# A change to a kernel

A Trainium2 kernel in raw Bass. Each change is traced through the code before it is run; then its result is given, and at the end why.

## The inputs

From the reference program:

~~~python
D_MODEL = 1024
BATCH = 1
SEQ = 256
DEPTH = 2
N_MIXERS = 2
ROPE_THETA = 500000.0
ROT_DIM = 16
Q_BLOCK = 128
NORM_EPS = 1e-6
NEG_INF = -1e30
DA_HEAD_DIM = 64
DA_V_DIM = 2 * DA_HEAD_DIM
DA_HEADS = D_MODEL // DA_V_DIM
NSA_HEAD_DIM = 64
NSA_HEADS = D_MODEL // NSA_HEAD_DIM
NSA_KV_GROUPS = 2
NSA_HEADS_PER_GROUP = NSA_HEADS // NSA_KV_GROUPS
NSA_CMP_BLOCK = 32
NSA_CMP_STRIDE = 16
NSA_CMP_HIDDEN = 4 * NSA_HEAD_DIM
NSA_SEL_BLOCK = 64
NSA_TOP_N = 16
NSA_WINDOW = 512
NSA_FORCE = 1e4
NSA_IN_DIM = NSA_HEADS * NSA_HEAD_DIM + 6 * NSA_KV_GROUPS * NSA_HEAD_DIM + 3 * NSA_HEADS
MOE_GROUPS = 4
MOE_EXPERTS_PER_GROUP = 8
MOE_EXPERTS = MOE_GROUPS * MOE_EXPERTS_PER_GROUP
MOE_TOP_K = 2
MOE_HIDDEN = D_MODEL // 4
N_MEM = 256
MLSTM_HEADS = 4
MLSTM_HEAD_DIM = D_MODEL // 16
MLSTM_WIDTH = MLSTM_HEADS * MLSTM_HEAD_DIM
MLSTM_CHUNK = 64
MLSTM_CONV = 4
CONF_CHANNELS = D_MODEL // 4
CONF_KERNEL = 31
FOX_HEADS = 8
FOX_HEAD_DIM = D_MODEL // 16
FOX_BLOCK = 128
def setup_inputs(seed=0):
    out = dict(first_inputs(seed))
    for name, value in second_inputs(seed + 1).items():
        if name != "x":
            out[name + "_2"] = value
    return out
def setup_inputs(seed=0):
    import zlib
    import numpy as np
    out = dict(_drawn_inputs(seed))
    spreads = {}
    factors = {'nsa_cmp_pos': 4.171,
     'nsa_cmp_b1': 8.0,
     'moe_b_group': 4.867,
     'moe_b_expert': 2.715,
     'mlstm_conv_b_2': 3.1,
     'mlstm_b_i_2': 64.0,
     'conf_ln_w_2': 3.873,
     'conf_ln_b_2': 2.941,
     'norm_xattn_w_2': 4.175,
     'norm_mem_w_2': 3.564,
     'norm_final_w_2': 8.416,
     'norm_ffn_w_2': 3.726}
    for name, (base, spread) in spreads.items():
        noise = np.random.default_rng([zlib.crc32(name.encode()), seed]).standard_normal(out[name].shape)
        drawn = base * np.exp(spread * noise) if base else spread * noise
        out[name] = __import__('jax').numpy.asarray(drawn.astype(out[name].dtype))
    for name, factor in factors.items():
        out[name] = (out[name] * factor).astype(out[name].dtype)
    return out
~~~

## The kernel

This version passes the check below. Parts that the changes do not touch are left out, as marked.

~~~python
import math
from contextlib import ExitStack
import numpy as np
import concourse.bass as bass
from concourse import mybir
P = 128
D = 1024
T = 256
KC = D // P
NTILE = 256
HID = 256
NEG = -1e30
# ... lines 13 to 20 left out
LEAD = 10
FIXED = 3
TMAX = 18
NENT = 4 * (TMAX + 1)
M2 = FF2 // HID
TAIL = 6
# ... lines 27 to 32 stand in the diff
          "a1": [(4, j - 2, j + 1) for j in range(8)] + [(5, j + 8, j + 1) for j in range(8)]}
ADA_ROUTE = {"normed": (0, 3), "tokens": (3, 5), "counts": (5, 7), "gathered": (7, 8)}
F32 = mybir.dt.float32
I32 = mybir.dt.int32
ALU = mybir.AluOpType
ACT = mybir.ActivationFunctionType
AX = mybir.AxisListType
ROW_TILES = [
    [("ada_b", 96), ("c", 8), ("cmp_b1", 4), ("subln", 1)],
    [("norm_g", 32), ("final_g", 8), ("norm_mix", 16), ("norm_x", 16), ("norm_mem", 16),
     ("norm_ffn", 16), ("norm_final", 8)],
# ... lines 44 to 48 left out
for _t, _rows in enumerate(ROW_TILES):
# ... lines 50 to 53 left out
CONSTS = [("ident", P), ("mean_d", P), ("invfreq", 1), ("eps", 1), ("halfpi", 1), ("mean_128", P), ("mean_64", P),
# ... lines 55 to 147 left out
def build(nc, t):
    ctx = ExitStack()
    with ctx:
# ... lines 151 to 153 left out
        def S(name):
            if name not in sems:
                sems[name] = ctx.enter_context(nc.semaphore(name))
            return sems[name]
# ... lines 158 to 161 left out
        X = sb("X", [P, KC, T])
        H = sb("H", [P, KC, T])
        MEM = sb("MEM", [P, KC, T])
        BIG = sb("BIG", [P, 4 * KC, T])
        Q = BIG[:, 0:KC, :]
        K = BIG[:, KC:2 * KC, :]
        V = BIG[:, 2 * KC:3 * KC, :].rearrange("p (s c) t -> p s (c t)", s=2)
        O = BIG[:, 3 * KC:4 * KC, :]
        OTOK = O.rearrange("p (s c) t -> p s (c t)", s=2)
        YTOK = Q.rearrange("p (s c) t -> p s (c t)", s=2)
        flat = BIG[:, :, :].rearrange("p c t -> p (c t)")
        HTOK = flat[:, 0:2048].rearrange("p (s d) -> p s d", s=2)
        HG4 = flat[:, 2048:3072].rearrange("p (k n) -> p k n", k=KC)
        PICK4 = flat[:, 3072:3328].rearrange("p (s i n) -> p s i n", s=2, i=4)
        PICKW4 = flat[:, 3328:3584].rearrange("p (s i n) -> p s i n", s=2, i=4)
        PUT4 = flat[:, 3584:3840]
        YTK4 = flat[:, 3840:4864]
        SIL4 = flat[:, 4864:5120]
# ... lines 180 to 184 left out
        COUNT, SIZE, EXIST, BS, TOT, CUM, RANK, N3, HALVES, MM, M2X, C1, C2 = (
            few(i, n) for i, n in enumerate((1, 4, 4, 8, 8, 8, 8, 1, 16, 1, 1, 1, 1)))
# ... lines 187 to 198 left out
        SQ = sb("SQ", [P, KC, T])
# ... lines 200 to 208 left out
        RS = sb("RS", [P, 2, T])
# ... lines 210 to 243 left out
        PSB = [ctx.enter_context(nc.psum_tensor(f"B{i}", [P, 512], F32)) for i in range(8)]
# ... lines 245 to 251 left out
        def con(name, n=None, rows=P):
            a = CAT[name]
            return CON[0:rows, a:a + (n or dict(CONSTS)[name])]
        def col(name, i=0):
            return COLS[:, COL[name] + i:COL[name] + i + 1]
        ident = con("ident")
        def two(ap):
            return ap.rearrange("p (s t) -> p s t", s=2)
# ... lines 260 to 263 left out
        def pair(**kw):
            j = dict(kind="std", scale=0.125, mask=causal, keys=[128, 256], rows=[128, 128], turns=(0, 1),
# ... lines 266 to 296 left out
        def x_pairs():
            return [pair(q=[Q[:, h, :] for h in hs], k=[K[:, h, :] for h in hs], mask=nomask, keys=[256, 256], dv=128,
                         scale=128 ** -0.5, parts=(0, 0), outs=list(hs),
# ... lines 300 to 332 left out
        def cols8(name, l=0):
            return COLS[:, COL[name] + l * KC:COL[name] + l * KC + KC]
# ... lines 335 to 344 left out
        def nth(tag):
            return ORDER.index(tag) + 1
        def filled(tag):
            return KC * (FILLED.index(tag) + 1)
# ... lines 349 to 388 left out
        def _(sp):
            for i in range(4):
                n = sum(k for _, k in ROW_TILES[i])
                sp.dma_start(SQ[0:n, i, 0:P], t[f"rows{i}"]).then_inc(S("rows_in"), 16)
            sp.dma_start(CON[:, 0:NFIRST], t["consts"][:, 0:NFIRST]).then_inc(S("con_in"), 16)
            sp.dma_start(BIG[:, 16:24, :].rearrange("p (s c) t -> p s (c t)", s=2),
                         t["x"].rearrange("(s p) d -> p s d", p=P)).then_inc(S("x_in"), 16)
            def wait_free(holder):
# ... lines 397 to 399 left out
                if kind == "static":
                    sp.wait_ge(S("a_used"), n + 1)
            def load_unit(name, i, src):
# ... lines 403 to 406 left out
                sp.dma_start(W[:, slot, 0:width], src).then_inc(S(f"a_in{slot}"), 16)
# ... lines 408 to 411 left out
            def load_item(tag, w, u, src):
                n = UNITS[tag]
                if u >= NWIDE:
                    sp.wait_ge(S(f"f_used_{tag}"), w * n + (u - NWIDE + 1))
# ... lines 416 to 421 left out
                else:
                    last = max(k for k in range(n) if k % NWIDE == u)
                    sp.wait_ge(S(f"f_used_{tag}"), (w - 1) * n + (last + 1))
                sp.dma_start(unit(u), src).then_inc(landed(0, u)[0], 16)
            def wait_lent(tag, u):
                if tag == "m2" and u == "mem":
                    sp.wait_ge(S("a_used"), AT["x_k1", NTILES["x_k1"] - 1] + 1)
                elif tag == "m2" and u == "pre":
                    sp.wait_ge(S("scores"), BEFORE["fx1"][0] + len(ATTENDED["fx1"]))
                elif u in ("low", "high"):
                    a = {"m0": "a0", "m1": "a1", "m2": "xt1"}[tag]
                    sp.wait_ge(S("mixed"), BEFORE[a][0] + len(ATTENDED[a]))
                elif u == "sq":
                    sp.wait_ge(S("normed"), filled(tag))
                elif u == "h":
                    sp.wait_ge(S("htok_mm"), 4 * NTH[tag] + 4)
            def load_part(tag, w, part, sources):
                first = isinstance(w, int) and 3 * w + part < NCYC
                if not isinstance(w, int):
                    sp.wait_ge(S(f"f_used_{tag}"), w * 9 + (3 * part - 6))
                elif not first:
                    sp.wait_ge(S(f"f_used_{tag}"), 9 * w + 3 * part - 3 * NCYC + 3)
                units = units3(tag, w, part)
                for j, src in sources.items():
# ... lines 446 to 451 left out
                    sp.dma_start(units[j], src).then_inc(landed3(tag, w, part)[0], 16)
            def load_triple(tag, w, src):
                at = w * 3
                firsts = {j: sp.value_load(FIRST[0:1, at + j:at + j + 1] if isinstance(w, int) else FIRST[0:1, bass.ds(at + j, 1)],
# ... lines 456 to 458 left out
            def load_triples(tag, src):
# ... lines 460 to 462 left out
                sp.wait_ge(S("plan"), NTH[tag] + 1)
                for w in range(FIXED, LEAD):
                    load_triple(tag, w, src)
                triples = sp.value_load(ITEMS[0:1, 0:1], min_val=LEAD + 1, max_val=TMAX)
                with sp.Fori(LEAD, triples) as w:
                    load_triple(tag, w, src)
                if tag == "m1":
                    sp.dma_start(OTOK, t["mem"].rearrange("(s p) d -> p s d", p=P)).then_inc(S("x_in"), 16)
                sp.wait_ge(S(f"f_used_{tag}"), triples * 9)
            def load_wide(tag, src):
                order = wide_order(M2)
                for u, (c, part) in enumerate(order):
                    load_item(tag, 0, u, src[3 * c + part])
                sp.wait_ge(S("plan"), NTH[tag] + 1)
                final = sp.value_load(ITEMS[0:1, 1:2], min_val=1 + TAIL, max_val=W2 - 1)
                with sp.Fori(0, final) as before:
                    first = sp.value_load(FIRST[0:1, bass.ds(before + 1, 1)], min_val=0, max_val=3 * M2 * (E2 - 1))
                    for u, (c, part) in enumerate(order):
                        load_item(tag, before + 1, u, src[bass.ds(first + (3 * c + part), 1)].rearrange("a p n -> p (a n)"))
            def load_rest():
                sp.dma_start(CON[:, NFIRST:], t["consts"][:, NFIRST:]).then_inc(S("rest_in"), 16)
                sp.dma_start(SMW[:, :], t["small"]).then_inc(S("rest_in"), 16)
                sp.dma_start(RB[:, :, :].rearrange("p a b -> p (a b)"),
                             t["route_b"].to_broadcast([P, 108])).then_inc(S("rest_in"), 16)
                sp.dma_start(PB[:, :], t["pre_b"]).then_inc(S("rest_in"), 16)
                sp.dma_start(W2D[:, :, :, :].rearrange("p a b c -> p (a b c)"), t["cmp_w2"]).then_inc(S("rest_in"), 16)
            for run in RUNS:
# ... lines 490 to 493 left out
                else:
                    for name in run:
                        if name == "d0":
                            for c, part in chunk_order(M2):
                                load_unit("d0", (c, part), t["wf2"][3 * c + part])
                        elif name.startswith("ada"):
                            for k in range(KC):
                                load_unit(name, k, t["ada"][KC * int(name[3:]) + k])
                        else:
# ... lines 503 to 510 stand in the diff
        @block.tensor
        def _(pe):
            def mm(out, lhsT, rhs, start, stop, **kw):
                return nc.tensor.matmul(out, lhsT, rhs, start=start, stop=stop, **kw)
            pe.wait_ge(S("con_in"), 16)
            pe.wait_ge(S("rows_in"), 64)
            for i in range(4):
                n = sum(k for _, k in ROW_TILES[i])
                last = nc.tensor.transpose(PSB[3][:, i * P:i * P + n], SQ[0:n, i, 0:P], ident[0:n, 0:n])
            last.then_inc(S("cols_mm"), 1)
            def turn_in(r):
                src = V if r < 4 else OTOK
                for c in range(2):
                    for s in range(2):
                        cc = 2 * (r % 4) + c
                        last = nc.tensor.transpose(PSB[4 + r % 4][:, c * T + s * P:c * T + s * P + P],
                                                   src[:, s, cc * P:cc * P + P], ident)
# ... lines 528 to 539 left out
            def ada_turn(i):
# ... lines 541 to 543 left out
                for b in range(4):
                    last = nc.tensor.transpose(ADA_COLS[i][:, P * b:P * b + P], ADA_ROWS[i][:, P * b:P * b + P], ident)
# ... lines 546 to 558 left out
            def tile(name, i, src, tokens=False, nk=KC, fresh=None, halfway=None):
# ... lines 560 to 564 left out
                for s in range(2):
                    for k in range(nk):
                        if fresh == "heads" and s == 0:
                            pe.wait_ge(S("group_done"), k + 1)
                        elif fresh and s == 0:
                            pe.wait_ge(S("normed"), filled(fresh) - KC + k + 1)
# ... lines 571 to 586 left out
            def mean_along(tag, i):
                pe.wait_ge(S("squares"), 4 * (nth(tag) - 1) + i + 1)
                for k in ((0, 1) if i == 2 else (6, 7)):
                    last = mm(PSB[3][:, 0:T], con("mean_d"), SQ[:, k, :], k == 0, k == 7)
                if i == 3:
                    last.then_inc(S("mean_sq"), 1)
            def mean_of(tag, i):
                pe.wait_ge(S("squares"), 4 * (nth(tag) - 1) + i + 1)
                for k in (2 * i, 2 * i + 1):
                    last = mm(PSB[3][:, 0:T], con("mean_d"), SQ[:, k, :], k == 0, k == KC - 1)
                if i == 3:
                    last.then_inc(S("mean_sq"), 1)
            def norm(tag):
                for i in range(4):
                    mean_of(tag, i)
# ... lines 602 to 691 left out
            def head_mean(h):
                pe.wait_ge(S("group_sq"), h + 1)
                mm(HEADSQ[h % 2], con("mean_128"), SQ[:, 2 + h % 4, :], True, True).then_inc(S("group_mean"), 1)
# ... lines 695 to 701 left out
            def route(tag, small):
                pe.wait_ge(S("rest_in"), 80)
                a, w = SAT[small]
                for k in range(KC):
                    pe.wait_ge(S("normed"), filled(tag) - KC + k + 1)
# ... lines 707 to 959 left out
            def ffn(tag, n):
                base = AT[tag, (0, 0)]
                def gate_up(c):
# ... lines 963 to 967 left out
                    for half in range(2):
                        for s in range(2):
                            for k in range(KC):
                                if c == 0 and half == 0 and s == 0:
                                    pe.wait_ge(S("normed"), filled(tag) - KC + k + 1)
# ... lines 973 to 992 left out
            def cmp_mlps():
# ... lines 994 to 1007 left out
                nc.tensor.transpose(PSB[6][:, P:2 * P], H1ROWS, ident).then_inc(S("cmp_out"), 1)
# ... lines 1009 to 1057 left out
            for b in range(2):
                for kt in range(2):
                    last = nc.tensor.transpose(PSB[7][:, (2 * b + kt) * P:(2 * b + kt) * P + P],
                                               K[:, 3 + 2 * b, kt * P:kt * P + P], ident)
# ... lines 1062 to 1072 left out
            norm("f1")
            for k in range(KC):
                last = mm(PSB[2][:, 0:T], GAIN2[:, k:k + 1].to_broadcast([P, P]), SQ[:, k, :], k == 0, k == KC - 1)
            last.then_inc(S("mean_sq"), 1)
# ... lines 1077 to 1079 left out
            for l in range(2):
                if l:
                    norm("x1")
                inn = f"mix_in{l}"
                a, w = SAT[f"pre{l}"]
                for k in range(KC):
                    pe.wait_ge(S("normed"), filled(f"x{l}") - KC + k + 1)
                    for r, (c0, c1) in enumerate(((0, 4), (4, 8), (8, 16))):
                        last = mm(PSB[2][BLK * r:BLK * r + c1 - c0, 0:T], SMW[:, a + k * w + c0:a + k * w + c1], H[:, k, :],
                                  k == 0, k == KC - 1)
                last.then_inc(S("pre_mm"), 1)
                for i in range(4):
                    tile(inn, i, H)
                    if l == 0 and i == 0:
                        norm("mem")
                pe.wait_ge(S("pre_rows"), l + 1)
                for r in range(2):
                    for s in range(2):
                        last = nc.tensor.transpose(PSB[6][:, (2 * r + s) * 4:(2 * r + s) * 4 + 4],
                                                   PRE[0:4, 5 + r, s * P:s * P + P], ident[0:4, 0:4])
                last.then_inc(S("mcol_mm"), 1)
                tile(inn, 4, H, tokens=True)
                tile(inn, 5, H)
# ... lines 1103 to 1105 left out
                tile(inn, 6, H)
# ... lines 1107 to 1109 left out
                tile(inn, 7, H)
                turn(1)
                mix(0)
                tile(inn, 8, H)
                mix(1)
                tile(inn, 9, H)
# ... lines 1116 to 1118 left out
                tile(inn, 10, H, tokens=True)
                scores(1)
                group_mean(f"gm{l}", "mean_64", 1)
                tile(inn, 11, H, tokens=True)
# ... lines 1123 to 1125 left out
                tile(f"x_v{l}", 0, H, tokens=True, fresh=f"mem{l}")
# ... lines 1127 to 1130 left out
                tile(f"x_v{l}", 1, H, tokens=True)
# ... lines 1132 to 1138 left out
                tile(f"x_k{l}", 0, H)
# ... lines 1140 to 1143 left out
                for c in range(2):
                    last = mm(LNVAR, con("mean_256"), SQ[:, 6 + c, :], c == 0, c == 1)
                last.then_inc(S("ln_mm"), 1)
                tile(f"x_k{l}", 1, H)
# ... lines 1148 to 1156 left out
                tile(f"x_q{l}", 0, H, fresh=f"xa{l}")
                mean_along(f"xa{l}", 3)
                tile(f"x_q{l}", 1, H, halfway=scores_of_the_first)
# ... lines 1160 to 1172 left out
                tile(f"x_o{l}", 2, O, nk=4)
                tile(f"x_o{l}", 3, O, nk=4)
                mean_along(tag, 2)
                mean_along(tag, 3)
                if l == 0:
                    ffn(tag, M2)
# ... lines 1179 to 1196 stand in the diff
            def lin(name, i, out, func=ACT.Copy):
                act.wait_ge(S("a_used"), AT[name, i] + 1)
                fn(out, two(PSB[(LIN0[name] + i) % 2][:, :]), func).then_inc(S("lin_act"), 1)
            def inverse_root(out, mean, name, count):
                fn(out, mean, ACT.Ln, bias=con("eps")).then_inc(S(name), 1)
                act.wait_ge(S(name), 2 * count - 1)
                fn(out, out, ACT.Exp, scale=-0.5).then_inc(S(name), 1)
            def norm_root(tag):
                act.wait_ge(S("mean_sq"), nth(tag))
                inverse_root(RS[:, 1 if tag == "mem" else 0, :], PSB[3][:, 0:T], "rms", nth(tag))
# ... lines 1207 to 1209 left out
            def norm_shift(tag):
                _, dst, _, shift = NORMS[tag]
                if shift is not None:
                    for c in range(KC):
                        act.wait_ge(S("scaled"), shifted(tag) + c + 1)
                        fn(dst[:, c, :], SQ[:, c, :], ACT.Identity, bias=shift[:, c:c + 1]).then_inc(
                            S("normed"), 1)
            def norm(tag):
                norm_root(tag)
                norm_shift(tag)
            def copy_in(r):
                act.wait_ge(S("x_tr"), r + 1)
                dst = X if r < 4 else MEM
                fn(dst[:, 2 * (r % 4):2 * (r % 4) + 2, :], two(PSB[4 + r % 4][:, :]), ACT.Copy).then_inc(
                    S("x_cp"), 1)
            def ada_copy(i):
# ... lines 1226 to 1228 left out
                fn(ADA_ROWS[i], PSB[1][:, :], ACT.Copy).then_inc(S("ada_copied"), 1)
            def steps(tag):
                pairs = ATTENDED[tag]
                p0, o0 = BEFORE[tag]
                def exps(p):
                    x, a = pairs[p], ATT[:, p % 3]
                    act.wait_ge(S("masked"), p0 + p + 1)
                    if x["kind"] == "cmp":
                        fn(a[:, :, :, 0:15], a[:, :, :, 0:15], ACT.Exp).then_inc(S("exps"), 1)
                        return
                    for u in range(2):
                        for qt in range(2):
                            w = a[:, u, qt, 0:x["keys"][qt]]
                            if x["kind"] == "ml":
                                h = x["h"] + u
                                last = fn(w, w, ACT.Exp, bias=MCOL[:, 0, qt, h:h + 1])
                            else:
                                last = fn(w, w, ACT.Exp, bias=NM[:, p % 2, u, qt:qt + 1],
                                          accum_out=SUM[:, p % 2, u, qt:qt + 1])
                    last.then_inc(S("exps"), 1)
                def transposed(p):
# ... lines 1250 to 1253 left out
                    for u in x["turns"]:
                        bank = [PSB[6], PSB[2]][u]
                        for kt, kr in enumerate(x["rows"]):
                            q0 = 0 if full(x, kt, 0) else P
                            last = fn(PT[0:kr, u, kt, q0:T], bank[0:kr, kt * T + q0:kt * T + T], ACT.Copy)
                    last.then_inc(S("turned_out"), 1)
                def outputs(p):
# ... lines 1261 to 1263 left out
                    for u, out in enumerate(x["outs"]):
                        fn(O[:, out, :], out_bank(tag, p, u)[:, 0:T], ACT.Copy).then_inc(S("outputs"), 1)
# ... lines 1266 to 1286 left out
            def head_root(h):
# ... lines 1288 to 1290 left out
                inverse_root(RS[:, h % 2, :], HEADSQ[h % 2], "group_rms", h + 1)
            def group_mean(tag, n):
                for r in range(n):
# ... lines 1294 to 1296 left out
                    inverse_root(RS[:, :, :], two(PSB[3][:, :]), "group_rms", GROUPED[tag] + r + 1)
            def route(tag):
                act.wait_ge(S("re"), NTH[tag] + 1)
                fn(RV[:, 6:8, :], RV[:, 4:6, :], ACT.Exp).then_inc(S("rx"), 1)
                if tag != "m2":
                    act.wait_ge(S("rg"), NTH[tag] + 1)
                    fn(R1[:, :, 0:4], R1[:, :, 0:4], ACT.Exp).then_inc(S("rx"), 1)
            def tokens(tag):
                for r in range(4):
                    act.wait_ge(S("htok_mm"), 4 * NTH[tag] + r + 1)
                    fn(HTOK[:, :, r * T:(r + 1) * T], two(PSB[4 + r][:, :]), ACT.Copy).then_inc(
                        S("htok"), 1)
            def moe_triples(tag):
                tokens(tag)
                def gathered(w):
                    act.wait_ge(S(f"gath_{tag}"), w + 1)
                    for b in range(2):
                        last = fn(HG4[:, 4 * b:4 * b + 4, :].rearrange("p k n -> p (k n)"), PSB[2 + b][:, :], ACT.Copy)
                    last.then_inc(S(f"hg_{tag}"), 1)
                def triple(w):
# ... lines 1317 to 1321 left out
                    fn(AT4.rearrange("p h n -> p (h n)"), PSB[1][:, 0:T], ACT.Copy).then_inc(S(f"at_{tag}"), 1)
                    fn(PUT4, PSB[1][:, T:2 * T], ACT.Copy).then_inc(S(f"put_{tag}"), 1)
                    gathered(w + 1)
                    act.wait_ge(S(f"f_used_{tag}"), w * 9 + 9)
                    for half in range(2):
                        fn(YTK4[:, 512 * half:512 * half + 512], PSB[4 + half][:, :], ACT.Copy).then_inc(
# ... lines 1328 to 1337 left out
            def moe_wide(tag):
# ... lines 1339 to 1346 left out
                def put(w):
                    act.wait_ge(S(f"put_mm_{tag}"), w + 1)
                    fn(PUT.rearrange("p q t -> p (q t)"), PSB[6][:, :], ACT.Copy).then_inc(S(f"put_{tag}"), 1)
# ... lines 1350 to 1386 left out
            def ffn(tag, n):
                base = AT[tag, (0, 0)]
                for c in range(n):
# ... lines 1390 to 1392 left out
                    fn(A1[:, c % 2, :, :], two(PSB[2 * (c % 2)][:, :]), ACT.Silu).then_inc(S(f"silu_{tag}"), 1)
# ... lines 1394 to 1403 left out
            fn(CACT[:, :, :], cols8("c").unsqueeze(2).to_broadcast([P, KC, BLK]), ACT.Silu).then_inc(S("cact"), 1)
# ... lines 1405 to 1410 left out
            fn(COS[:, :], SM[:, 0, 0, :], ACT.Sin, scale=-1.0, bias=con("halfpi")).then_inc(S("tables"), 1)
            root_tables()
            act.wait_ge(S("angles_dots"), 3)
            fn(LAM[:, 2:4], LAM[:, 0:2], ACT.Exp).then_inc(S("tables"), 1)
# ... lines 1415 to 1428 left out
            norm("n1")
# ... lines 1430 to 1438 left out
            for kv in range(2):
                for s in range(2):
                    last = fn(H1G[:, kv, s, :], PSB[6][:, P + (2 * kv + s) * 32:P + (2 * kv + s) * 32 + 30],
                              ACT.Gelu_apprx_tanh, bias=H1[:, kv, s, 0:1])
# ... lines 1443 to 1445 left out
            fn(KVT[:, :, :, :].rearrange("p a b c -> p (a b c)"), PSB[7][:, :], ACT.Copy).then_inc(S("kvt"), 1)
            attend("a1")
            norm("m1")
# ... lines 1449 to 1451 left out
            act.wait_ge(S("mean_sq"), nth("f1"))
            fn(RS[:, 0, :], PSB[3][:, 0:T], ACT.Ln, bias=con("eps")).then_inc(S("rms"), 1)
            act.wait_ge(S("rms"), 2 * nth("f1") - 1)
            fn(RS[:, 1, :], RS[:, 0, :], ACT.Exp, scale=-1.0).then_inc(S("f1_mean"), 1)
            fn(RS[:, 0, :], RS[:, 0, :], ACT.Exp, scale=-0.5).then_inc(S("rms"), 1)
            act.wait_ge(S("f1_mean"), 2)
            fn(RS[:, 1, :], RS[:, 1, :], ACT.Ln, bias=con("eps")).then_inc(S("rms"), 1)
            act.wait_ge(S("rms"), 2 * nth("x0") - 1)
            fn(RS[:, 1, :], RS[:, 1, :], ACT.Exp, scale=-0.5).then_inc(S("rms"), 1)
            for r in range(4, 8):
                copy_in(r)
            for l in range(2):
                if l:
                    norm("x1")
# ... lines 1466 to 1468 left out
                for r, rows in enumerate((4, 4, 8)):
                    last = fn(PRE[0:rows, r, :], PSB[2][BLK * r:BLK * r + rows, 0:T], ACT.Copy)
                last.then_inc(S("pre"), 1)
                act.wait_ge(S("pre_abs"), l + 1)
                fn(PRE[:, 7:9, :], PRE[:, 7:9, :], ACT.Exp, scale=-1.0).then_inc(S("pre_ln"), 1)
                act.wait_ge(S("pre_ln"), 2 * l + 1)
                fn(PRE[:, 7:9, :], PRE[:, 7:9, :], ACT.Ln, bias=con("ones", 1, rows=8)).then_inc(S("pre_ln"), 1)
                lin(name, 0, K[:, 2:4, :])
                if l == 0:
                    act.wait_ge(S("normed"), filled("x0"))
# ... lines 1479 to 1490 left out
                fn(MCOL[:, 0, :, :], PSB[6][:, 0:8].rearrange("p (s h) -> p s h", s=2), ACT.Copy,
                   scale=-1.0).then_inc(S("mcol"), 1)
                fn(MCOL[:, 1, :, :], PSB[6][:, 8:16].rearrange("p (s h) -> p s h", s=2), ACT.Exp,
                   scale=-1.0).then_inc(S("mcol"), 1)
# ... lines 1495 to 1524 left out
                inverse_root(RS[:, 0, :], LNVAR, "ln_rs", l + 1)
                act.wait_ge(S("ln_out"), l + 1)
                for c in range(2):
                    last = fn(O[:, 2 + c, :], LNM[:, c, :], ACT.Silu, scale=col("ln_w", 2 * l + c),
                              bias=col("ln_b", 2 * l + c))
# ... lines 1530 to 1534 left out
                norm(f"xa{l}")
# ... lines 1536 to 1541 left out
                outputs(1)
                tag = "d0" if l == 0 else "m2"
                norm(tag)
                if l == 0:
                    ffn(tag, M2)
                else:
# ... lines 1548 to 1557 stand in the diff
            def link(ins):
                pool_n[0] += 1
                ins.then_inc(S("pool_done"), 1)
                pool.wait_ge(S("pool_done"), pool_n[0])
            pool.wait_ge(S("f1_mean"), 1)
            nc.gpsimd.memset(PRE[:, :, :], 0.0).then_inc(S("pre_zero"), 1)
# ... lines 1564 to 1585 left out
        def _(dve):
# ... lines 1587 to 1592 left out
            def squares_of(tag, i):
                src, c = NORMS[tag][0], 2 * i
                v.tensor_tensor(SQ[:, c:c + 2, :], src[:, c:c + 2, :], src[:, c:c + 2, :],
                                ALU.mult).then_inc(S("squares"), 1)
            def norm_squares(tag):
                for i in range(4):
                    if tag in ("n0", "mem"):
                        dve.wait_ge(S("x_cp"), i + 1 if tag == "n0" else i + 5)
                    squares_of(tag, i)
            def norm_apply(tag, root=RS[:, 0, :]):
                src, dst, gain, shift = NORMS[tag]
                dve.wait_ge(S("rms"), 2 * nth(tag))
                for c in range(KC):
                    ins = v.scalar_tensor_tensor(out=(dst if shift is None else SQ)[:, c, :], in0=src[:, c, :],
                                                 scalar=gain[:, c:c + 1], in1=root,
                                                 op0=ALU.mult, op1=ALU.mult)
                    ins.then_inc(S("normed" if shift is None else "scaled"), 1)
                if shift is None:
                    dve.wait_ge(S("normed"), filled(tag))
            def norm(tag):
                norm_squares(tag)
                norm_apply(tag)
            def ada_take(i):
# ... lines 1616 to 1623 left out
                for part, gain in ((1, 0), (4, 1), (7, 2), (10, 3)):
                    if part // 2 == i:
                        link(v.scalar_tensor_tensor(out=AG[:, gain, :], in0=MODS[:, part * KC:part * KC + KC], scalar=1.0,
                                                    in1=cols8("norm_g", gain), op0=ALU.add, op1=ALU.mult))
            def rope(tag, pairs):
                for r, (x, _) in enumerate(pairs):
                    dve.wait_ge(S("rope_mm"), ROPED[tag] + r + 1)
                    v.tensor_tensor(PR[:, r % 2, :, :], two(PSB[4 + r % 2][:, :]), over2(SIN[:, :]), ALU.mult)
                    link(v.tensor_tensor(x, x, over2(COS[:, :]), ALU.mult))
                    v.tensor_tensor(x, x, PR[:, r % 2, :, :], ALU.add).then_inc(S("rope_use"), 1)
            def steps(tag):
                pairs = ATTENDED[tag]
                p0, o0 = BEFORE[tag]
                def front(p):
# ... lines 1638 to 1642 left out
                    if x["kind"] == "cmp":
                        few, top = a[:, :, :, 0:15], MX[:, p % 2, :, :]
                        for u in range(2):
                            ins = v.scalar_tensor_tensor(out=a[:, u, :, 0:15], in0=two(bank[u][:, :])[:, :, 0:15], scalar=x["scale"],
                                                         in1=two(con("cmp_mask"))[:, :, 0:15], op0=ALU.mult, op1=ALU.add)
                        link(ins)
                        link(v.tensor_reduce(top, few, AX.X, ALU.max))
# ... lines 1650 to 1652 left out
                    for u in range(2):
                        for qt in range(2):
# ... lines 1655 to 1657 left out
                            else:
                                ins = v.tensor_tensor_reduce(
                                    out=a[:, u, qt, 0:kk], in0=bank[u][:, qt * T:qt * T + kk], in1=x["mask"][qt],
                                    scale=x["scale"], scalar=-3e38, op0=ALU.add, op1=ALU.max,
# ... lines 1662 to 1666 left out
                def back(p):
# ... lines 1668 to 1670 left out
                    if x["kind"] == "ml":
                        for u in range(2):
                            for qt in range(2):
                                kk = x["keys"][qt]
                                ins = v.tensor_tensor_reduce(
                                    out=a[:, u, qt, 0:kk], in0=PSB[4 + u][:, qt * T:qt * T + kk],
                                    in1=a[:, u, qt, 0:kk], scale=x["scale"], scalar=0.0, op0=ALU.mult,
# ... lines 1678 to 1726 left out
            def head_square(h):
# ... lines 1728 to 1730 left out
                v.tensor_tensor(SQ[:, 2 + h % 4, :], O[:, h, :], O[:, h, :], ALU.mult).then_inc(S("group_sq"), 1)
# ... lines 1732 to 1735 left out
            def residual(name, i, gate=None):
# ... lines 1737 to 1750 left out
                if tag.startswith("xa"):
                    for k in (c, c + 1):
                        v.tensor_scalar(H[:, k, :], X[:, k, :], NORMS[tag][2][:, k:k + 1], None, ALU.mult).then_inc(
# ... lines 1754 to 1756 left out
                else:
                    link(v.tensor_tensor(SQ[:, c:c + 2, :], X[:, c:c + 2, :], X[:, c:c + 2, :], ALU.mult))
                    dve.wait_ge(S("squares"), 4 * (nth(tag) - 1) + i)
                    v.tensor_tensor(SQ[:, 0:2, :], SQ[:, 0:2, :], SQ[:, c:c + 2, :], ALU.add).then_inc(S("squares"), 1)
# ... lines 1761 to 1839 left out
            def moe_triples(tag, gate):
# ... lines 1841 to 1902 left out
                def who_is_where():
# ... lines 1904 to 1914 left out
                    v.tensor_reduce(HOT[:, 4, :], HOT[:, 0:4, :].rearrange("p a n -> p n a"), AX.X, ALU.add).then_inc(
# ... lines 1916 to 1969 left out
            def moe_wide(tag):
# ... lines 1971 to 1996 left out
                def plan(part):
# ... lines 1998 to 2051 left out
                    elif part == 1:
                        for s in range(2):
                            link(v.tensor_tensor(by_block(rest), each(POS[:, s, 0:sets]), by_block(full), ALU.subtract))
                            link(v.tensor_tensor(got, hot, by_item(rest), ALU.mult))
                            link(v.tensor_reduce(IPOS[:, s, 0:wmax], got, AX.X, ALU.add))
                            link(v.tensor_copy(by_block(small), each(CTOK[:, s, 0:sets])))
                            link(v.tensor_tensor(got, hot, by_item(small), ALU.mult))
                            link(v.tensor_reduce(IWT[:, s, 0:wmax], got, AX.X, ALU.add))
                    else:
# ... lines 2061 to 2063 left out
                        link(v.tensor_reduce(WRK[:, 288:288 + wmax], got, AX.X, ALU.add))
# ... lines 2065 to 2089 left out
                def item(w, many, before=None, final=False):
                    if before is None:
                        v.memset(YB, 0.0).then_inc(S(f"y_{tag}"), 1)
                    for s, now in enumerate(steps):
# ... lines 2094 to 2117 left out
                many = dve.value_load(ITEMS[0:1, 0:1], min_val=1, max_val=wmax - TAIL - 1)
                with dve.Fori(0, many) as before:
                    item(before + 1, True, before)
                for p, big in enumerate(TAIL_BIG):
                    item(many + (p + 1), big, many + p, p == TAIL - 1)
                final = many + TAIL
# ... lines 2124 to 2131 stand in the diff
                    dve.wait_ge(S(f"silu_{tag}"), c + 1)
                    if c >= 2:
                        dve.wait_ge(S("a_used"), base + after_down(n, c - 2))
                    v.tensor_tensor(A2[:, c % 2, :, :], A1[:, c % 2, :, :], two(PSB[2 * (c % 2) + 1][:, :]),
                                    ALU.mult).then_inc(S(f"up_{tag}"), 1)
                dve.wait_ge(S("a_used"), base + after_down(n, n - 1))
                for b in range(4):
                    link(v.tensor_tensor(X[:, 2 * b:2 * b + 2, :], two(PSB[4 + b][:, :]),
                                         X[:, 2 * b:2 * b + 2, :], ALU.add))
                    squares_of("x1", b)
# ... lines 2142 to 2162 left out
            for i in range(2):
                ins = v.tensor_tensor_reduce(out=PR[:, 0, i, 0:64], in0=LAMR[:, 128 * i:128 * i + 64],
                                             in1=LAMR[:, 128 * i + 64:128 * i + 128], scale=1.0, scalar=0.0,
# ... lines 2166 to 2174 left out
            norm_apply("n0")
            dve.wait_ge(S("normed"), filled("n0"))
# ... lines 2177 to 2187 left out
            norm_apply("m0")
# ... lines 2189 to 2192 left out
            norm_apply("n1")
# ... lines 2194 to 2221 left out
            norm_apply("m1")
            route("m1", 1, 36)
            moe_triples("m1", mods(1, 5))
            for i in range(4):
                c = 2 * i
                v.tensor_tensor(SQ[:, c:c + 2, :], X[:, c:c + 2, :], X[:, c:c + 2, :],
                                ALU.mult).then_inc(S("squares"), 1 if i < 3 else 5)
            dve.wait_ge(S("rms"), 2 * nth("f1"))
            for c in range(KC):
                if c == 5:
                    dve.wait_ge(S("mean_sq"), nth("x0"))
                    dve.wait_ge(S("f1_mean"), 1)
                    v.tensor_tensor(RS[:, 1, :], RS[:, 1, :], PSB[2][:, 0:T], ALU.mult).then_inc(S("f1_mean"), 1)
                v.scalar_tensor_tensor(out=X[:, c, :], in0=X[:, c, :], scalar=cols8("final_g")[:, c:c + 1],
                                       in1=RS[:, 0, :], op0=ALU.mult, op1=ALU.mult).then_inc(S("normed"), 1)
            dve.wait_ge(S("normed"), filled("f1"))
            for l in range(2):
                norm_apply(f"x{l}", RS[:, 1 - l, :])
                if l == 0:
                    norm_squares("mem")
                    dve.wait_ge(S("mean_sq"), nth("mem"))
# ... lines 2243 to 2249 left out
                for r, rows in enumerate((4, 4, 8)):
# ... lines 2251 to 2280 left out
                if l == 0:
                    dve.wait_ge(S("rms"), 2 * nth("mem"))
                    for c in range(KC):
                        v.tensor_tensor(MEM[:, c, :], MEM[:, c, :], RS[:, 1, :], ALU.mult).then_inc(S("normed"), 1)
                    dve.wait_ge(S("normed"), filled("mem"))
# ... lines 2286 to 2296 left out
                link(v.tensor_tensor(O[:, 0:2, :], O[:, 0:2, :], RS[:, :, :], ALU.mult))
# ... lines 2298 to 2304 left out
                for c in range(KC):
                    v.tensor_scalar(H[:, c, :], MEM[:, c, :], cols8("norm_mem", l)[:, c:c + 1], None,
                                    ALU.mult).then_inc(S("normed"), 1)
# ... lines 2308 to 2313 left out
                v.tensor_tensor(SQ[:, 6:8, :], LNM[:, :, :], LNM[:, :, :], ALU.mult).then_inc(S("ln_sq"), 1)
                back(3)
                dve.wait_ge(S("ln_rs"), 2 * l + 2)
                v.tensor_tensor(LNM[:, :, :], LNM[:, :, :], over2(RS[:, 0, :]), ALU.mult).then_inc(
# ... lines 2318 to 2321 left out
                dve.wait_ge(S("rms"), 2 * nth(f"xa{l}"))
                for i in range(2):
                    n = AT[f"x_q{l}", i]
                    dve.wait_ge(S("a_used"), n + 1)
                    v.tensor_tensor(Q[:, 2 * i:2 * i + 2, :], two(PSB[(LIN0[f"x_q{l}"] + i) % 2][:, :]),
                                    over2(RS[:, 0, :]), ALU.mult).then_inc(S("lin_dve"), 1)
# ... lines 2328 to 2332 left out
                for i in range(4):
                    residual(f"x_o{l}", i)
                tag = "d0" if l == 0 else "m2"
                norm_apply(tag)
                if l == 0:
                    ffn(tag, M2)
# ... lines 2339 to 2345 stand in the diff
    c["ident"][i, i] = 1.0
    c["mean_d"][:] = 1.0 / D
    c["mean_128"][:] = 1.0 / 128
    c["mean_256"][:] = 1.0 / 256
    c["mean_64"][:] = (i[:, None] // 64 == i[None, :] // 64) / 64.0
    for p in range(P):
# ... lines 2352 to 2368 left out
    c["eps"][:] = EPS
# ... lines 2370 to 2386 left out
    both = np.stack([w.reshape(e, KC, P, m, HID) for w in (gate, up)], axis=4)
# ... lines 2388 to 2390 left out
def lay_out(x):
# ... lines 2392 to 2396 left out
    rows = {"ada_b": r(x["ada_b"]), "c": r(x["c"]), "cmp_b1": r(x["nsa_cmp_b1"]), "subln": r(x["diff_subln_g"]),
            "norm_g": r(x["norm_g"]), "final_g": r(x["final_g"]), "norm_mix": r(x["norm_mix_w_2"]),
            "norm_x": r(x["norm_xattn_w_2"]), "norm_mem": r(x["norm_mem_w_2"]), "norm_ffn": r(x["norm_ffn_w_2"]),
            "norm_final": r(x["norm_final_w_2"]), "conf_w": r(x["conf_conv_w_2"]), "ml_w": r(x["mlstm_conv_w_2"]),
            "ml_b": r(x["mlstm_conv_b_2"]), "conf_b": r(x["conf_conv_b_2"]), "ln_w": r(x["conf_ln_w_2"]),
            "ln_b": r(x["conf_ln_b_2"]), "ml_norm": r(x["mlstm_norm_w_2"]), "cmp_pos": r(x["nsa_cmp_pos"])}
    for i, names in enumerate(ROW_TILES):
# ... lines 2404 to 2455 left out
~~~

## The check

Each version is built for the chip and then run in the instruction-level simulator with its race detector on. The run must end, and the outputs must be finite and agree with the reference within bounds. A version can fail by a data race, a semaphore race, a deadlock, NaN or inf, wrong values, a read of memory that it has not written, or a refusal by the build. The simulator fills memory that was never written with NaN and refuses most reads of bytes that still belong to an earlier tile. The race detector takes semaphore waits and drains, with what follows from them, as order. Queue order serves between TensorE's matmuls and transposes, except in the row-tile case below; on another engine it does not order a compute instruction's write after an earlier compute instruction's read, whatever the distance. It also counts as data races, when nothing orders them, two engines on one PSUM bank and 32-partition quadrant, reads included; two matmuls from different row tiles of one tiling mode into one bank and quadrant; and two Pool instructions in which different Q7 cores both read or both write the same 16 partitions, the cores being counted from each operand's start partition. A wait on an engine's compute instruction covers its earlier compute instructions. Most reads of SBUF or PSUM bytes last written under another tensor's name are refused, padding included.

## Change 1, to the kernel above

~~~diff
--- before.py
+++ after.py
@@ -27,6 +27,7 @@
 W2 = 17
 FEW = 64
 CANDS = 3 * E2
+LAST = (0, 2, 1, 3)
 NFREE = 2048
 SETS_ADA = 2 * 6 * D // NFREE
 ADA_IN = {"a0": [(1, -2, 2), (1, -1, 4), (1, 0, 6), (1, 1, 8), (2, 3, 3), (2, 4, 6), (2, 5, 8)],
@@ -503,8 +504,9 @@
                             load_group(name)
                             if name == "diff_q":
                                 load_rest()
-            for r in range(4):
-                sp.wait_ge(S("y_out"), r + 1)
+            for j, r in enumerate(LAST):
+                sp.wait_ge(S("y_out"), j + 1)
+                sp.wait_ge(S("normed"), filled("y") + j + 1)
                 sp.dma_start(t["out"].rearrange("(s p) d -> p s d", p=P)[:, :, r * T:(r + 1) * T],
                              YTOK[:, :, r * T:(r + 1) * T]).then_inc(S("out_done"), 16)
             sp.wait_ge(S("out_done"), 64)
@@ -1179,18 +1181,27 @@
                 else:
                     route(tag, "route2")
                     moe_wide(tag)
-            for j, i in enumerate((0, 2, 1, 3)):
+            def mean_of_tokens(j):
                 pe.wait_ge(S("squares"), 4 * (nth("y") - 1) + j + 1)
-                for k in (2 * i, 2 * i + 1):
-                    last = mm(PSB[3][:, 0:T], con("mean_d"), SQ[:, k, :], k == 0, k == KC - 1)
-            last.then_inc(S("mean_sq"), 1)
-            for r in range(4):
-                pe.wait_ge(S("normed"), filled("y") - KC + 2 * r + 2)
+                for k in (2 * LAST[j], 2 * LAST[j] + 1):
+                    for s in range(2):
+                        last = mm(PSB[2 + s][:, 0:2], SQ[:, k, s * P:s * P + P], con("mean_d")[:, 0:2], k == 0, k == KC - 1)
+                return last
+            def turn_out(j):
+                r = LAST[j]
+                pe.wait_ge(S("normed"), filled("y") - KC + 2 * j + 2)
                 for s in range(2):
                     for c in range(2):
                         last = nc.tensor.transpose(PSB[4 + r][:, s * T + c * P:s * T + c * P + P],
                                                    H[:, 2 * r + c, s * P:s * P + P], ident)
                 last.then_inc(S("y_tr"), 1)
+            mean_of_tokens(0)
+            mean_of_tokens(1)
+            turn_out(0)
+            mean_of_tokens(2)
+            mean_of_tokens(3).then_inc(S("mean_sq"), 1)
+            for j in range(1, 4):
+                turn_out(j)
         @block.scalar
         def _(act):
             fn = nc.scalar.activation
@@ -1548,10 +1559,15 @@
                     route(tag)
                     moe_wide(tag)
                 root_tables()
-            norm("y")
-            for r in range(4):
-                act.wait_ge(S("y_tr"), r + 1)
-                fn(YTOK[:, :, r * T:(r + 1) * T], two(PSB[4 + r][:, :]), ACT.Copy).then_inc(S("y_out"), 1)
+            act.wait_ge(S("mean_sq"), nth("y"))
+            fn(RS[:, 0, 0:1], PSB[2][:, 0:1], ACT.Ln, bias=con("eps"))
+            fn(RS[:, 0, 1:2], PSB[3][:, 0:1], ACT.Ln, bias=con("eps")).then_inc(S("rms"), 1)
+            act.wait_ge(S("rms"), 2 * nth("y") - 1)
+            fn(RS[:, 0, 0:2], RS[:, 0, 0:2], ACT.Exp, scale=-0.5).then_inc(S("rms"), 1)
+            act.wait_ge(S("rms"), 2 * nth("y"))
+            for j, r in enumerate(LAST):
+                act.wait_ge(S("y_tr"), j + 1)
+                fn(YTOK[:, 0, r * T:(r + 1) * T], PSB[4 + r][:, 0:T], ACT.Copy, scale=RS[:, 0, 0:1]).then_inc(S("y_out"), 1)
         @block.gpsimd
         def _(pool):
             pool_n = [0]
@@ -2124,8 +2140,12 @@
                 for r in range(2):
                     added(final, r)
                     dve.wait_ge(S(f"added_{tag}"), final * 4 + (2 * r + 2))
-                    squares_of("y", r)
-                    squares_of("y", r + 2)
+                    for i in (r, r + 2):
+                        squares_of("y", i)
+                    for i in (r, r + 2):
+                        for c in (2 * i, 2 * i + 1):
+                            v.tensor_scalar(H[:, c, :], X[:, c, :], cols8("norm_final")[:, c:c + 1], None,
+                                            ALU.mult).then_inc(S("normed"), 1)
             def ffn(tag, n):
                 base = AT[tag, (0, 0)]
                 for c in range(n):
@@ -2339,7 +2359,11 @@
                 else:
                     route(tag, 2, E2)
                     moe_wide(tag)
-            norm_apply("y")
+            dve.wait_ge(S("rms"), 2 * nth("y"))
+            for j, r in enumerate(LAST):
+                dve.wait_ge(S("y_tr"), j + 1)
+                v.tensor_scalar(YTOK[:, 1, r * T:(r + 1) * T], PSB[4 + r][:, T:2 * T], RS[:, 0, 1:2], None,
+                                ALU.mult).then_inc(S("normed"), 1)
 def constants():
     c = {n: np.zeros((P, k), np.float32) for n, k in CONSTS}
     i = np.arange(P)
~~~

### Trace

1. The hunks, in order.
- Hunk 1 adds LAST = (0, 2, 1, 3).
- Hunk 2 (SP): the output DMAs go in LAST order, each waiting on y_out j+1 and on normed filled("y")+j+1; reads YTOK.
- Hunk 3 (PE): the mean of squares is formed per token in PSB[2+s][:, 0:2], SQ stationary, mean_d[:, 0:2] moving; the transposes of H into PSB[4+r] go in LAST order, interleaved with the means; squares, normed, mean_sq, y_tr.
- Hunk 4 (ACT): Ln and Exp into RS[:, 0, 0:2] from PSB[2] and PSB[3]; copies PSB[4+r][:, 0:T] into YTOK[:, 0] with scale; rms, y_tr, y_out.
- Hunk 5 (DVE, end of moe_wide): H = X * norm_final, eight increments of normed.
- Hunk 6 (DVE): norm_apply("y") is replaced by a scaling of PSB[4+r][:, T:2T] into YTOK[:, 1]; rms, y_tr, normed.

2. Count of normed. Write F = filled("y"). The old norm_apply("y") raised normed from F-8 to F; the old PE wait `filled("y") - KC + 2 * r + 2` confirms this, and shows that y took the branch without shift. The new DVE order writes H chunks for r=0: i=0,2, chunks 0,1,4,5; for r=1: i=1,3, chunks 2,3,6,7. The counts run F-7 to F. turn_out(0) reads chunks 0,1 and waits F-6; turn_out(1) has r=2, chunks 4,5, waits F-4; turn_out(2) has r=1, chunks 2,3, waits F-2; turn_out(3) reads 6,7, waits F. Each wait matches its chunks. Hunk 6 adds F+1 to F+4, and SP waits F+1 to F+4. All twelve increments are on DVE in the printed lines, so each value has one source.

3. Count of squares. DVE still issues i = 0, 2, 1, 3, and mean_of_tokens(j) waits base+j+1 and reads chunks 2*LAST[j] and the next. k runs 0,1,4,5,2,3,6,7: start on k=0, stop on k=7. The order agrees with the old loop.

4. The new matmul. lhsT is SQ[:, k, 128 tokens], [128,128]; rhs is [128,2] of 1/1024; out is [128,2] fp32, the same mean in both columns. Group s=0 is in bank 2, group s=1 in bank 3, so neither start clears the bits of the other. turn_out(0) falls inside the open groups but writes bank 4. The accumulation is intact. The single mean_sq increment sits on the last matmul (k=7, s=1), and the Trainium skill (PSUM — Partial Sum Buffer) states that matmuls complete in program order, so it covers bank 2 as well.

5. Is PSB[2] free when PE first writes it? The old tail used only PSB[3] and PSB[4..7]. What moe_wide does with bank 2 is in lines left out. PE does wait on squares, which follows DVE's wait on `added_{tag}`. Nothing is concluded here.

6. Is PSB[4] free for turn_out(0)? It now comes before mean_sq and rms, where formerly it followed them. Its wait normed F-6 covers every DVE instruction up to the write of chunk 1, so added(final, 0) but not added(final, 1). Which banks added reads is left out. This stays open.

7. The writes of H on DVE. They moved ahead of the rms wait, which formerly implied that all earlier PE work had ended. Their input X is covered by `dve.wait_ge(S(f"added_{tag}"), final * 4 + (2 * r + 2))`, the line that also serves squares_of. The earlier readers of H in moe_wide are in lines left out. The operands are legal: SBUF input, fp32 pointer scalar, the form of the norm_mem scaling.

8. ACT roots. Write n = nth("y"). Two Ln instructions write RS[:, 0, 0:1] and RS[:, 0, 1:2]; the second increments rms to 2n-1, and a wait on it covers the first. Exp raises rms to 2n. ACT waits 2n before using RS as scale, and DVE waits 2n too. The rms count equals that of inverse_root. After the transposes the partition is the token inside block s, so RS[:, 0, s] is the right factor for half s. The values equal x * gain * rsqrt(mean + eps), as before. Both RS columns are written before any read.

9. YTOK writes. YTOK is Q viewed [P, 2, 1024]. ACT writes s=0, DVE writes s=1, disjoint bytes. The DMA for r waits on both y_out j+1 and normed F+j+1. DVE is a new writer of YTOK; earlier ACT accesses are covered through rms 2n and earlier PE accesses through y_tr. This closes.

10. The readers of PSB[4+r]. PSB[i] is [P, 512] fp32, 2 KiB per partition, one bank. ACT reads `PSB[4 + r][:, 0:T]`, columns 0 to 255. DVE reads `PSB[4 + r][:, T:2 * T]`, columns 256 to 511. Both cover all 128 partitions, so all four quadrants of the same bank. Question: does anything order the two reads?
- j=0, bank 4: ACT waits rms 2n and y_tr 1. DVE waits rms 2n and y_tr 1. The rms increment comes from the Exp, which precedes the ACT copy, so it tells DVE nothing of that copy. y_tr comes from PE, whose turn_out(0) waits only on normed F-6, a count reached before the DVE read.
- j=1, bank 6: both wait y_tr 2 only. DVE does not wait y_out; ACT does not wait normed F+1 or F+2.
- j=3, bank 7: both wait y_tr 4, which follows normed F, again before any of the new DVE reads of PSUM.
The only lines that wait on y_out and on normed above F are on SP, downstream of both engines. No chain leads from an ACT copy to a DVE read or back. Both loops are printed whole in the diff.

11. The rule. The check counts two engines on one bank and quadrant as a data race, reads included. The Trainium skill (PSUM — Partial Sum Buffer) states that a ScalarE read with a VectorE read of one bank and quadrant collides even on disjoint columns, and warns to guard by bank and quadrant, not by address. The old code read both halves with one ACT instruction; the split creates the conflict. At j=0 both engines are released by the same rms increment.

12. Deadlock. PE needs squares base+1, base+2, normed F-6, then squares base+3, base+4. DVE produces these without waiting on the tail of PE: its next new wait is rms 2n, after all eight H writes. ACT needs mean_sq, given after mean_of_tokens(3). y_tr reaches 4 once normed reaches F. No cycle appears.

13. Weighing. The counts, values and shapes close, and the new operands show no printed ground for refusal. Steps 5 to 7 leave possible races in unseen lines; they would be of the same class. The conflict of step 10 is unordered on every schedule and is met at j=0 on PSB[4]. The forecast is a data race, a PSUM bank conflict between the ACT copy and the DVE scaling.

Verdict before the run: it fails with a data race (chance of passing: 4 in 100).

### Result

The version failed with a data race.

~~~text
PsumBankConflict: PSUM bank conflict (core 0): DVE READ(B4) and the earlier Activation READ(B4) both use PSUM bank 4, partitions 0-31, and nothing orders them: the earlier instruction is Activation instruction #895 and engine DVE is only synchronized with Activation instructions through #894.
Prior Instruction I-14820 : ACT Activation wait:S[y_tr]>=1 out=[dt.float32@BIG_set:[[8192, 128], [1, 256]]] in=[dt.float32@B4_set:[[512, 128], [1, 256]], 0, dt.float32@RS_set:[[512, 128], [1, 1]], 0] func=ActivationFunctionType.Copy  update:S[y_out]++1
Current Instruction I-19131 : DVE TensorScalarPtr wait:S[y_tr]>=1 out=[dt.float32@BIG_set+1024:[[8192, 128], [1, 256]]] in=[dt.float32@B4_set+256:[[512, 128], [1, 256]], dt.float32@RS_set+1:[[512, 128], [1, 1]]] op0=AluOpType.mult reverse0=False op1=AluOpType.bypass reverse1=False apply_transpose=False is_tensor_scalar_addr=False is_scalar_tensor_tensor=False is_tensor_tensor_scan=False negate_second_output=False  update:S[normed]++1
~~~

## Trying a fix

Step 10 found this: Activation instruction #895, the copy of PSB[4][:, 0:T] behind y_tr 1, and the DVE scaling of PSB[4][:, T:2 * T] read bank B4, and DVE knows Activation only through #894. DVE needs the copy's own y_out count, bank by bank; the other three banks share the slip.

~~~diff
--- before.py
+++ after.py
@@ -2362,5 +2362,5 @@
             dve.wait_ge(S("rms"), 2 * nth("y"))
             for j, r in enumerate(LAST):
-                dve.wait_ge(S("y_tr"), j + 1)
+                dve.wait_ge(S("y_out"), j + 1)
                 v.tensor_scalar(YTOK[:, 1, r * T:(r + 1) * T], PSB[4 + r][:, T:2 * T], RS[:, 0, 1:2], None,
                                 ALU.mult).then_inc(S("normed"), 1)
~~~

The ACT copy of bank 4+r raises y_out to j+1 after its own y_tr wait, so the DVE read follows both the copy and the transposes. The split stays: ACT may copy the next bank while DVE scales this one. ACT never waits on these DVE scalings, so no cycle arises, and SP's counts stand. The left-out uses of banks, H and YTOK in moe_wide remain a small risk, since the run had already reached bank 4's reads. Chance of passing: 88 in 100.

The patched version passed the check.

The pass confirms that DVE's wait on `y_out` orders the two reads of each bank; the patched version was not run on a chip. It cures the fault in all four banks. It gives up the overlap of the two half copies of one bank, though ACT may still copy the next bank while DVE scales. Keeping the two token halves in different banks at `turn_out` would be another place to mend. A bank that then held halves of two `r` would need its later transposes ordered after any reads already made of it.

## Why change 1 failed

The check counts two engines on one PSUM bank and quadrant as a data race, reads included. The Trainium skill (PSUM — Partial Sum Buffer) gives the same rule for the chip, disjoint columns included. Before the change one ACT instruction read each whole bank, so no second reader existed.

A chip would be harmed (not run): by that page, overlapping reads raise `PSUM_COLLISION`, status 1004, and mostly return wrong data.

The trace in hindsight. Step 10 decided it, with step 11's rule.

One inference of step 2 does not follow: that the old PE wait "shows that y took the branch without shift". `norm_shift` also increments `normed` eight times, so that wait fits either branch. `NORMS` is left out, so the claim had no printed support, though it is borne out: the patched version scales by `norm_final` with no shift and agrees with the reference. Its counts, F-6, F-4, F-2, F and F+1 to F+4, hold.

Steps 5 to 7 rested on left-out lines of `moe_wide`. The patched version keeps the means in `PSB[2 + s]`, the early write of bank 4 and the early H writes, so the detector accepts them there; a chip was not run.

To carry over. When a PSUM evacuation is split between ScalarE and VectorE, map each read to its bank and quadrant: disjoint columns of one `[P, 512]` fp32 tensor can still collide unless the two reads are ordered, or the engines read different banks or different quadrants.
